# A change to a kernel

A Trainium2 kernel in raw Bass. Each change is traced through the code before it is run; then its result is given, and at the end why.

## The inputs

From the reference program:

~~~python
D_MODEL = 1024
BATCH = 1
SEQ = 512
DEPTH = 1
CHUNK = 64
ATT_HEADS = 16
ATT_KV_HEADS = 2
ATT_HEAD_DIM = 64
ATT_GROUP = ATT_HEADS // ATT_KV_HEADS
WINDOW = 128
WINDOW_CHUNKS = WINDOW // CHUNK
ATT_Q_W = ATT_HEADS * ATT_HEAD_DIM
ATT_KV_W = ATT_KV_HEADS * ATT_HEAD_DIM
DN_HEADS = 8
DN_KEY_DIM = 128
DN_VAL_DIM = 128
DN_QK_W = DN_HEADS * DN_KEY_DIM
DN_V_W = DN_HEADS * DN_VAL_DIM
CONV_K = 4
CONV_W = 2 * DN_QK_W + DN_V_W
N_BRANCHES = 2
IN_SPLITS = (ATT_Q_W, ATT_KV_W, ATT_KV_W, CONV_W, DN_HEADS, DN_HEADS, DN_V_W, N_BRANCHES * D_MODEL)
IN_COLS = sum(IN_SPLITS)
D_FF = 4 * D_MODEL
EPS = 1e-6
NEG_BIG = -1e30
kernel_name = "hybrid_swa_sink_gated_deltanet_block"
_drawn_inputs = setup_inputs
def setup_inputs(seed: int = 0) -> dict:
    key = jax.random.key(seed)
    ks = jax.random.split(key, 16)
    f32 = jnp.float32
    def normal(k, shape, scale):
        return jax.random.normal(k, shape, f32) * scale
    x = normal(ks[0], (BATCH, SEQ, D_MODEL), 1.0)
    norm_mix_w = 1.0 + normal(ks[1], (DEPTH, D_MODEL), 0.02)
    w_in = normal(ks[2], (DEPTH, D_MODEL, IN_COLS), D_MODEL ** -0.5)
    b_gate = normal(ks[3], (DEPTH, N_BRANCHES * D_MODEL), 0.02)
    attn_sinks = normal(ks[4], (DEPTH, ATT_HEADS), 0.5)
    conv_w = normal(ks[5], (DEPTH, CONV_K, CONV_W), CONV_K ** -0.5)
    a_log = jnp.log(jax.random.uniform(ks[6], (DEPTH, DN_HEADS), f32, 1.0, 16.0))
    dt = jnp.exp(jax.random.uniform(ks[7], (DEPTH, DN_HEADS), f32, math.log(1e-3), math.log(1e-1)))
    dt_bias = dt + jnp.log(-jnp.expm1(-dt))
    dn_norm_w = 1.0 + normal(ks[8], (DEPTH, DN_VAL_DIM), 0.02)
    w_branch_attn = normal(ks[9], (DEPTH, ATT_Q_W, D_MODEL), ATT_Q_W ** -0.5)
    w_branch_delta = normal(ks[10], (DEPTH, DN_V_W, D_MODEL), DN_V_W ** -0.5)
    w_out = normal(ks[11], (DEPTH, D_MODEL, D_MODEL), D_MODEL ** -0.5)
    norm_mlp_w = 1.0 + normal(ks[12], (DEPTH, D_MODEL), 0.02)
    w_mlp_up = normal(ks[13], (DEPTH, D_MODEL, D_FF), D_MODEL ** -0.5)
    w_mlp_down = normal(ks[14], (DEPTH, D_FF, D_MODEL), 0.5 * D_FF ** -0.5)
    final_norm_w = 1.0 + normal(ks[15], (D_MODEL,), 0.02)
    return {"x": x, "norm_mix_w": norm_mix_w, "w_in": w_in, "b_gate": b_gate,
            "attn_sinks": attn_sinks, "conv_w": conv_w, "a_log": a_log, "dt_bias": dt_bias,
            "dn_norm_w": dn_norm_w, "w_branch_attn": w_branch_attn,
            "w_branch_delta": w_branch_delta, "w_out": w_out, "norm_mlp_w": norm_mlp_w,
            "w_mlp_up": w_mlp_up, "w_mlp_down": w_mlp_down, "final_norm_w": final_norm_w}
def setup_inputs(seed=0):
    import zlib
    import numpy as np
    out = dict(_drawn_inputs(seed))
    spreads = {}
    factors = {'norm_mix_w': 4.726,
     'b_gate': 8.0,
     'attn_sinks': 8.0,
     'dn_norm_w': 8.0,
     'norm_mlp_w': 18.808,
     'final_norm_w': 8.08}
    for name, (base, spread) in spreads.items():
        noise = np.random.default_rng([zlib.crc32(name.encode()), seed]).standard_normal(out[name].shape)
        drawn = base * np.exp(spread * noise) if base else spread * noise
        out[name] = __import__('jax').numpy.asarray(drawn.astype(out[name].dtype))
    for name, factor in factors.items():
        out[name] = (out[name] * factor).astype(out[name].dtype)
    return out
~~~

## The kernel

This version passes the check below. Parts that the changes do not touch are left out, as marked.

~~~python
import math
from contextlib import ExitStack
import concourse.bass as bass
from concourse import mybir
from concourse.alu_op_type import AluOpType as ALU
F32 = mybir.dt.float32
F32R = mybir.dt.float32r
ACT = mybir.ActivationFunctionType
AX_X = mybir.AxisListType.X
P = 128
D = 1024
S = 512
KT = D // P
TT = S // P
C = 64
HD = 64
NH = 8
# ... lines 18 to 21 left out
HALVES = 2
GH = NH // HALVES
# ... lines 24 to 26 left out
COL_GATE = COL_DZ + D
N_CONV, N_DN, N_KV, N_GATE, N_BR, N_OUT, N_UP, N_DOWN = 24, 16, 2, 16, 8, 8, 32, 32
B_CONV = 0
# ... lines 30 to 45 stand in the diff
W0 = YD + 8 * S
(O_KQ, O_KD, O_X, O_T, O_Y, O_LT, O_INT, O_L, O_VTOK, O_R, O_VN, O_S, O_O, O_END) = (
    W0 + 1024 * k for k in (0, 2, 4, 5, 6, 7, 8, 9, 10, 11, 12, 13, 14, 15))
O_GATES = W0
O_P, O_PT, O_QS = W0 + 8192, W0 + 9216, W0 + 10240
O_KVS, O_KVT, O_VT2 = W0 + 11264, W0 + 12032, W0 + 13760
O_YATT = QKV + 16 * S
O_XN, O_PROW, O_JUNK0 = W0, W0 + 5120, W0 + 6144
O_X1, O_FW, O_JUNK1 = W0 + 8192, W0 + 12288, W0 + 4096
O_CONST = O_END
O_PT_PAR = O_CONST + 128 * len(CONSTS)
O_SMALL = O_PT_PAR + 128
ARENA = O_SMALL + 512
def build(nc, x, norm_mix_w, w_in, b_gate, attn_sinks, conv_w, a_log, dt_bias, dn_norm_w,
# ... lines 60 to 62 left out
    bra_v = w_branch_attn[0].rearrange("(k p) n -> p k n", p=P)
    brd_v = w_branch_delta[0].rearrange("(k p) n -> p k n", p=P)
    up_v = w_mlp_up[0].rearrange("(k p) n -> p k n", p=P)
    x_v = x[0].rearrange("(t p) n -> p t n", p=P)
    out_v = out[0].rearrange("(t p) n -> p t n", p=P)
    with ExitStack() as ctx:
        def sem(name):
            return ctx.enter_context(nc.semaphore(name))
        arena = ctx.enter_context(nc.sbuf_tensor("arena", [P, ARENA], F32))
        raw = ctx.enter_context(nc.sbuf_tensor("raw", [P, RS, D], F32))
        w_hi = ctx.enter_context(nc.sbuf_tensor("w_hi", [P, WS, D], F32R))
        w_lo = ctx.enter_context(nc.sbuf_tensor("w_lo", [P, WS, D], F32R))
        act_hi = ctx.enter_context(nc.sbuf_tensor("act_hi", [P, KT, S], F32R))
        act_lo = ctx.enter_context(nc.sbuf_tensor("act_lo", [P, KT, S], F32R))
        wb_hi = ctx.enter_context(nc.sbuf_tensor("wb_hi", [P, KT * 2 * NH], F32R))
        wb_lo = ctx.enter_context(nc.sbuf_tensor("wb_lo", [P, KT * 2 * NH], F32R))
        ps = ctx.enter_context(nc.psum_tensor("ps", [P, 8, 512], F32))
        def flat(off, n, p0=0, p1=P):
            return arena[p0:p1, off:off + n]
        def grid(off, a, b):
            return arena[:, off:off + a * b].rearrange("p (a b) -> p a b", a=a)
        def heads(bank):
            return ps[:, bank:bank + 2, :].rearrange("p b (h n) -> p (b h) n", n=128)
        qkv = grid(QKV, 24, S)
        yd = grid(YD, NH, S)
        KQ = arena[:, O_KQ:O_KQ + 2048].rearrange("p (h s n) -> p h s n", h=NH, s=2)
        KD = arena[:, O_KD:O_KD + 2048].rearrange("p (h c s n) -> p h c s n", h=NH, c=2, s=2)
        X, T, Y, LT, INT, L, VTOK, R, VN, ST, O = (
            grid(o, NH, 128) for o in (O_X, O_T, O_Y, O_LT, O_INT, O_L, O_VTOK, O_R, O_VN, O_S, O_O))
        EG, VS, TAILK = R, VN, L
        gates = grid(O_GATES, 16, S)
        PR, PT = grid(O_P, 8, 128), grid(O_PT, 8, 128)
# ... lines 95 to 98 left out
        yatt = grid(O_YATT, KT, S)
        xn = grid(O_XN, TT, D)
        x1 = grid(O_X1, TT, D)
# ... lines 102 to 110 left out
        ss, rstd = small(4), small(4)
# ... lines 112 to 121 left out
        eps_c, lnq_c, zero_c = small(1), small(1), small(1)
# ... lines 123 to 125 left out
        prow = flat(O_PROW, 128)
        bd_rows = arena[0:2 * NH, YD:YD + S]
        def mat(name, n=NH):
# ... lines 129 to 159 stand in the diff
        block = ctx.enter_context(nc.Block())
        @block.sync
        def _(sp):
            def load(b, i, src):
# ... lines 164 to 168 left out
                if len(src.shape) == 3:
                    dst = dst.rearrange("p (k n) -> p k n", k=KT)
# ... lines 171 to 184 stand in the diff
            load(1, 0, cols(w_in_v, COL_CONV + 128))
            sp.dma_start(alog, a_log[0:1, :].to_broadcast([P, NH])).then_inc(small_in, 16)
            sp.dma_start(dtb, dt_bias[0:1, :].to_broadcast([P, NH])).then_inc(small_in, 16)
            sp.dma_start(dnw, dn_norm_w.rearrange("a p -> p a")).then_inc(small_in, 16)
# ... lines 189 to 194 left out
            with sp.Fori(0, TT) as t:
                for k, c in enumerate((COL_DZ, COL_DZ + 128, COL_Q, COL_Q + 128)):
                    load(B_DN + k, t, cols(w_in_v, t * 256 + c))
            load(B_KV, 0, cols(w_in_v, COL_K))
            load(B_KV + 1, 0, cols(w_in_v, COL_V))
# ... lines 200 to 206 stand in the diff
            sp.wait_ge(ya_ok, S // C)
            sp.dma_start(x1[:, :, :], x_v[:, :, :]).then_inc(x_again, 16)
# ... lines 209 to 223 left out
        def _(pool):
            def lo(b, i=0):
                pool.wait_ge(w_hi_ok, b + WS * i + 1)
                pool.tensor_tensor(w_lo[:, b % WS, :], raw[:, b % RS, :], w_hi[:, b % WS, :].bitcast(F32),
                                   ALU.subtract).then_inc(w_ok, 1)
# ... lines 229 to 242 left out
            with pool.Fori(0, S // P) as s:
                for c in range(2):
                    pool.wait_ge(rden_ok, s * 2 + (c + 1))
# ... lines 246 to 254 stand in the diff
                m = None
# ... lines 256 to 272 stand in the diff
                    a = [h[:, slot, 128 * t:128 * t + 128] for h in (act_hi, act_lo)]
# ... lines 274 to 303 stand in the diff
                    block_f(WS + k, i)
            pe.wait_ge(g_ok, 1)
            pe.matmul(ps[:, 3, 0:32], const["tri"], dec, start=True, stop=True)
# ... lines 307 to 313 stand in the diff
                        m = pe.matmul(ps[:, 2 + 2 * n + g, :], const["ones"],
                                      (X, T)[n][:, GH * g:GH * g + GH, :], start=True, stop=True)
                    m.then_inc(ss_mm, 1)
                pe.wait_ge(g_now_ok, t + 1)
                for h in range(NH):
# ... lines 319 to 332 stand in the diff
                for h in range(NH):
                    m = pe.transpose(heads(2)[:, h, :], VS[:, h, :], const["ident"])
                m.then_inc(vt_mm, 1)
                for h in range(NH):
                    m = pe.transpose(heads(4)[:, h, :], KQ[:, h, 0, :], const["ident"])
                m.then_inc(kt_mm, 1)
                pe.wait_ge(l_ok, t + 1)
                pe.wait_ge(eg_ok, t + 1)
# ... lines 341 to 346 stand in the diff
                        if lv == 0:
                            pe.wait_ge(lt_ok, t + 1)
                            pe.wait_ge(x0_ok, t + 1)
                            pe.wait_ge(vtok_ok, t + 1)
                        else:
                            pe.wait_ge(x_upd, t * 8 + (2 * lv - 1 + g))
                        for h in range(GH * g, GH * g + GH):
# ... lines 354 to 359 stand in the diff
                            pe.wait_ge(t0_ok, t + 1)
# ... lines 361 to 375 stand in the diff
                    p0 = C * c
# ... lines 377 to 393 left out
                    for g in range(HALVES):
# ... lines 395 to 399 left out
                        for h in range(GH * g, GH * g + GH):
# ... lines 401 to 407 stand in the diff
                m.then_inc(on_mm, 1)
                pe.wait_ge(yd_ok, t * 2 + 2)
# ... lines 410 to 420 stand in the diff
                                      qs[c][64 * e:64 * e + 64, 2 * r:2 * r + 2, :].rearrange("p a b -> p (a b)"),
                                      kvs[c][64 * e:64 * e + 64, r // 2, :], start=r == 0, stop=True,
                                      skip_group_check=True)
# ... lines 424 to 434 stand in the diff
                    for j in range(2):
                        m = pe.matmul(ps[64 * e:64 * e + 64, 6, 256 * j:256 * j + 256], vt2[c][:, 64 * j:64 * j + 64],
# ... lines 437 to 462 stand in the diff
                    pe.wait_ge(a_ok, i * WS + (40 + k + 1))
                    block_t(B_DOWN + k, i, k, first and k == 0, last and k == WS - 1)
# ... lines 465 to 471 stand in the diff
                act.wait_ge(raw_in[b % RS], i * (16 * WS // RS) + 16 * (b // RS + 1))
# ... lines 473 to 500 stand in the diff
            act.wait_ge(small_in, 4 * 16)
            act.activation(alog, alog, ACT.Exp).then_inc(sm_act, 1)
# ... lines 503 to 521 left out
            with act.Fori(0, TT) as t:
# ... lines 523 to 546 left out
                for c in range(2):
# ... lines 548 to 553 left out
                    for g in range(HALVES):
                        hs = slice(GH * g, GH * g + GH)
# ... lines 556 to 579 left out
            act.wait_ge(yd_ok, 2 * TT)
            for j in range(2):
                act.activation(qkv[:, 4 * j:4 * j + 4, :], qkv[:, 4 * j:4 * j + 4, :], ACT.Silu).then_inc(dz_ok, 1)
# ... lines 583 to 637 stand in the diff
                    apart(act)
                    act.activation(a_t[:, bass.ds(i * WS + k, 1), :].rearrange("p a n -> p (a n)"), ps[:, k % 2, :],
                                   ACT.Relu).then_inc(relu_ok, 1)
# ... lines 641 to 647 stand in the diff
            for k in range(WS):
                squares_hi(k)
            with act.Fori(0, N_DOWN // WS - 1) as i:
                for k in range(WS):
                    hi(B_DOWN + WS + k, i)
# ... lines 653 to 660 stand in the diff
                for k in range(KT):
                    dve.wait_ge(a_hi_ok, done + k + 1)
                    dve.scalar_tensor_tensor(out=act_lo[:, k, :], in0=ps[:, k, :], scalar=par[:, row + k:row + k + 1],
                                             in1=act_hi[:, k, :].bitcast(F32), op0=ALU.mult,
                                             op1=ALU.subtract).then_inc(a_ok, 1)
            def split_lo(done, src):
                for k in range(KT):
                    dve.wait_ge(a_hi_ok, done + k + 1)
                    dve.tensor_tensor(act_lo[:, k, :], src[:, k, :], act_hi[:, k, :].bitcast(F32),
                                      ALU.subtract).then_inc(a_ok, 1)
            dve.memset(eps_c, EPS)
            dve.memset(zero_c, 0.0)
# ... lines 673 to 685 stand in the diff
            dve.wait_ge(small_in, 4 * 16)
            y3, z3 = (a.rearrange("p (t h) -> p t h", h=NH) for a in tmp)
            def rows(a):
# ... lines 689 to 725 left out
            with dve.Fori(0, TT) as t:
# ... lines 727 to 733 left out
                dve.tensor_tensor(L, mat("mask_l"), INT, ALU.subtract).then_inc(darg_ok, 1)
                dve.tensor_tensor(INT, mat("mask_t"), INT, ALU.add).then_inc(darg_ok, 1)
# ... lines 736 to 747 left out
                dve.wait_ge(l_raw, t + 1)
                dve.tensor_tensor(L, L, token_col(beta3), ALU.mult).then_inc(l_ok, 1)
                dve.wait_ge(l_ok, t + 1)
# ... lines 751 to 777 stand in the diff
                    own = slice(C * c, C * c + C)
                    for g in range(HALVES):
                        hs = slice(GH * g, GH * g + GH)
# ... lines 781 to 805 left out
            def attend(n, c, s, first):
                k0 = C if first else 0
                sc = heads(2)[:, :, k0:]
                prk = PR[:, :, k0:]
                w = 128 - k0
                dve.wait_ge(sc_mm, n + 1)
                dve.tensor_reduce(mx, sc, AX_X, ALU.max).then_inc(mx_ok, 1)
                dve.wait_ge(mx_ok, n + 1)
                dve.scalar_tensor_tensor(out=mx, in0=mx, scalar=HD ** -0.5, in1=sinks, op0=ALU.mult,
                                         op1=ALU.max).then_inc(m_ok, 1)
                dve.wait_ge(m_ok, n + 1)
                dve.scalar_tensor_tensor(out=prk, in0=sc, scalar=HD ** -0.5,
                                         in1=mx.unsqueeze(2).to_broadcast([P, 8, w]), op0=ALU.mult,
                                         op1=ALU.subtract).then_inc(pe_ok, 1)
                dve.tensor_tensor(es, sinks, mx, ALU.subtract).then_inc(esd_ok, 1)
                dve.wait_ge(exp_ok, n + 1)
                if first:
                    dve.memset(PR[:, :, 0:C], 0.0)
                dve.tensor_reduce(den, prk, AX_X, ALU.add).then_inc(den_ok, 1)
                dve.wait_ge(es_ok, n + 1)
                dve.wait_ge(den_ok, n * 2 + 1)
                dve.tensor_tensor(den, den, es, ALU.add).then_inc(den_ok, 1)
                dve.wait_ge(den_ok, n * 2 + 2)
                dve.reciprocal(den, den).then_inc(rden_ok, 1)
                for k in range(2):
                    dve.wait_ge(blk_mm, s * WS + (B_GATE + 2 * c + k + 1))
                    dve.tensor_scalar(gates[:, bass.ds(s * WS + (2 * c + k), 1), :].rearrange("p a n -> p (a n)"),
                                      ps[:, k, :], par[:, bass.ds(s * WS + (PR_GATE + 2 * c + k), 1)], None,
                                      ALU.add).then_inc(blk_read, 1)
                dve.wait_ge(pt_mm, n + 1)
                dve.tensor_copy(PT, heads(4)).then_inc(pt_ok, 1)
            dve.wait_ge(sink_ok, 2)
            attend(0, 0, 0, True)
            attend(1, 1, 0, False)
# ... lines 840 to 866 stand in the diff
                for k in range(WS):
                    dve.wait_ge(relu_ok, i * WS + (k + 1))
                    a = a_t[:, bass.ds(i * WS + k, 1), :].rearrange("p a n -> p (a n)")
                    dve.tensor_tensor(a, a, ps[:, k % 2, :], ALU.mult).then_inc(blk_read, 1)
            with dve.Fori(0, N_DOWN // WS) as i:
                for k in range(WS):
# ... lines 873 to 885 stand in the diff
          "w_branch_attn", "w_branch_delta", "w_out", "norm_mlp_w", "w_mlp_up", "w_mlp_down", "final_norm_w"]
def shape_constants(np):
    i, j = np.arange(P)[:, None], np.arange(P)[None, :]
    same = i // C == j // C
# ... lines 890 to 896 stand in the diff
# ... lines 897 to 905 left out
~~~

## The check

Each version is built for the chip and then run in the instruction-level simulator with its race detector on. The run must end, and the outputs must be finite and agree with the reference within bounds. A version can fail by a data race, a semaphore race, a deadlock, NaN or inf, wrong values, a read of memory that it has not written, or a refusal by the build. The simulator fills memory that was never written with NaN and refuses most reads of bytes that still belong to an earlier tile.

## Change 1, to the kernel above

~~~diff
--- before.py
+++ after.py
@@ -30,16 +30,16 @@
 B_DN = B_CONV + N_CONV
 B_KV = B_DN + N_DN
 B_GATE = B_KV + N_KV
-B_BRA = B_GATE + N_GATE
-B_BRD = B_BRA + N_BR
-B_OUT = B_BRD + N_BR
+B_BRD = B_GATE + N_GATE
+B_BRA = B_BRD + N_BR
+B_OUT = B_BRA + N_BR
 B_UP = B_OUT + N_OUT
 B_DOWN = B_UP + N_UP
 B_END = B_DOWN + N_DOWN
 WS = 4
 RS = 2
 PR_CONV, PR_MIX, PR_GATE, PR_MLP = 0, 96, 104, 120
-CONSTS = ["ident", "ones", "tri", "later", "mask_t", "mask_l", "m1", "m1t", "m2", "m4", "m8", "m16", "m32"]
+CONSTS = ["ident", "ones", "tri", "later", "mask_t", "mask_l", "m1", "m2", "m4", "m8", "m16", "m32"]
 LEVELS = ["m2", "m4", "m8", "m16", "m32"]
 QKV = 0
 YD = 24 * S
@@ -129,31 +129,32 @@
             return const[name].unsqueeze(1).to_broadcast([P, n, 128])
         def col(a, n=NH):
             return a.unsqueeze(2).to_broadcast([a.shape[0], n, 128])
-        consts_in, x_in, params_in, small_in, wb_in, x_again, out_sent = map(
-            sem, ["consts_in", "x_in", "params_in", "small_in", "wb_in", "x_again", "out_sent"])
+        x_in = [sem(f"x_in{t}") for t in range(TT)]
+        consts_in, params_in, small_in, wb_in, x_again, out_sent = map(
+            sem, ["consts_in", "params_in", "small_in", "wb_in", "x_again", "out_sent"])
         raw_in = [sem(f"raw_in{i}") for i in range(RS)]
         w_hi_ok, w_ok, blk_mm, blk_read = map(sem, ["w_hi_ok", "w_ok", "blk_mm", "blk_read"])
-        a_hi_ok, a_ok = sem("a_hi_ok"), sem("a_ok")
+        a_hi_ok, a_ok, a_free = sem("a_hi_ok"), sem("a_ok"), sem("a_free")
         par_mm, par_ok, ss_ok, ln_ok, rstd_ok, xn_ok, xt_mm = map(
             sem, ["par_mm", "par_ok", "ss_ok", "ln_ok", "rstd_ok", "xn_ok", "xt_mm"])
         wb_hi_ok, wb_ok, bd_mm, bd_ok, bdt_mm, sm, sm_act, g_ok, gc_mm, gc_ok, gt_ok = map(
             sem, ["wb_hi_ok", "wb_ok", "bd_mm", "bd_ok", "bdt_mm", "sm", "sm_act", "g_ok", "gc_mm", "gc_ok", "gt_ok"])
         conv_tap, conv_ok, eps_ok, sink_ok = sem("conv_tap"), sem("conv_ok"), sem("eps_ok"), sem("sink_ok")
         (sq_ok, ss_mm, lns_ok, rn_ok, g_now_ok, grow_mm, eg_ok, gl_ok, kq_ok, arg_ok, darg_ok, dexp_ok, gram_mm,
-         l_raw, l_ok, int_ok, vs_ok, lt_mm, vt_mm, kt_mm, lt_ok, vtok_ok, y1_ok, x0_ok, y2_ok, t0_ok, kdec_ok,
+         l_raw, l_ok, int_ok, vs_ok, lt_mm, vt_mm, kt_mm, lt_ok, vtok_ok, y1_ok, x0_ok, t0_ok, kdec_ok,
          y_mm, y_ok, xt2_mm, x_upd, t_upd, tb_ok, kdq_ok, kq_mm, r_ok, vn_mm, vn_ok, o_mm, su_mm, s_upd, o_ok,
          osq_ok, oss_ok, oln_ok, ors_ok, on_ok, on_mm, yd_ok, s0_ok) = map(sem, [
             "sq_ok", "ss_mm", "lns_ok", "rn_ok", "g_now_ok", "grow_mm", "eg_ok", "gl_ok", "kq_ok", "arg_ok",
             "darg_ok", "dexp_ok", "gram_mm", "l_raw", "l_ok", "int_ok", "vs_ok", "lt_mm", "vt_mm", "kt_mm",
-            "lt_ok", "vtok_ok", "y1_ok", "x0_ok", "y2_ok", "t0_ok", "kdec_ok", "y_mm", "y_ok", "xt2_mm",
+            "lt_ok", "vtok_ok", "y1_ok", "x0_ok", "t0_ok", "kdec_ok", "y_mm", "y_ok", "xt2_mm",
             "x_upd", "t_upd", "tb_ok", "kdq_ok", "kq_mm", "r_ok", "vn_mm", "vn_ok", "o_mm", "su_mm", "s_upd",
             "o_ok", "osq_ok", "oss_ok", "oln_ok", "ors_ok", "on_ok", "on_mm", "yd_ok", "s0_ok"])
         (dz_ok, ydz_ok, kv_pad, kv_ok, qs_ok, kvs_ok, sc_mm, vw_mm, vw_ok, mx_ok, m_ok, pe_ok, esd_ok, exp_ok,
          es_ok, den_ok, rden_ok, pn_ok, pt_mm, pt_ok, pv_mm, ya_ok) = map(sem, [
             "dz_ok", "ydz_ok", "kv_pad", "kv_ok", "qs_ok", "kvs_ok", "sc_mm", "vw_mm", "vw_ok", "mx_ok", "m_ok",
             "pe_ok", "esd_ok", "exp_ok", "es_ok", "den_ok", "rden_ok", "pn_ok", "pt_mm", "pt_ok", "pv_mm", "ya_ok"])
-        sig_ok, relu_ok, mg_ok, x1_ok, y_add, y_fin, fw_ok = map(
-            sem, ["sig_ok", "relu_ok", "mg_ok", "x1_ok", "y_add", "y_fin", "fw_ok"])
+        sig_ok, relu_ok, mg_ok, rows_mm, x1_ok, y_add, y_fin, fw_ok = map(
+            sem, ["sig_ok", "relu_ok", "mg_ok", "rows_mm", "x1_ok", "y_add", "y_fin", "fw_ok"])
         apart_sem = sem("apart")
         def apart(engine):
             engine.sem_inc(apart_sem, 1)
@@ -171,14 +172,15 @@
                 sp.dma_start(dst, src).then_inc(raw_in[b % RS], 16)
             def cols(view, c):
                 return view[:, :, bass.ds(c, 128)]
-            for t in range(TT):
-                sp.dma_start(xn[:, t, :], x_v[:, t, :]).then_inc(x_in, 16)
+            cflat = arena[:, O_CONST:O_CONST + 128 * len(CONSTS)]
+            for t in range(TT):
+                sp.dma_start(xn[:, t, :], x_v[:, t, :]).then_inc(x_in[t], 16)
+                if t == 1:
+                    sp.dma_start(cflat, shape_consts.rearrange("p a b -> p (a b)")).then_inc(consts_in, 16)
             sp.dma_start(prow[PR_CONV:PR_MIX, :], conv_w[0].rearrange("t (b p) -> (t b) p", p=P)).then_inc(params_in, 16)
             sp.dma_start(prow[PR_MIX:PR_GATE, :], norm_mix_w[0].rearrange("(b p) -> b p", p=P)).then_inc(params_in, 16)
             sp.dma_start(prow[PR_GATE:PR_MLP, :], b_gate[0].rearrange("(b p) -> b p", p=P)).then_inc(params_in, 16)
             sp.dma_start(prow[PR_MLP:P, :], norm_mlp_w[0].rearrange("(b p) -> b p", p=P)).then_inc(params_in, 16)
-            cflat = arena[:, O_CONST:O_CONST + 128 * len(CONSTS)]
-            sp.dma_start(cflat, shape_consts.rearrange("p a b -> p (a b)")).then_inc(consts_in, 16)
             sp.dma_start(wbeta.rearrange("p (k n) -> p k n", k=KT),
                          w_in_v[:, :, COL_BETA:COL_BETA + 2 * NH]).then_inc(wb_in, 16)
             load(0, 0, cols(w_in_v, COL_CONV))
@@ -200,7 +202,7 @@
             with sp.Fori(0, N_GATE // WS) as i:
                 for k in range(WS):
                     load(B_GATE + k, i, cols(w_in_v, i * 512 + (COL_GATE + 128 * k)))
-            for b0, view in ((B_BRA, bra_v), (B_BRD, brd_v)):
+            for b0, view in ((B_BRD, brd_v), (B_BRA, bra_v)):
                 with sp.Fori(0, N_BR // WS) as i:
                     for k in range(WS):
                         load(b0 + k, i, cols(view, i * 512 + 128 * k))
@@ -246,9 +248,9 @@
                     pool.tensor_tensor(PR, PR, col(den), ALU.mult).then_inc(pn_ok, 1)
                     lo(B_GATE + WS + 2 * c, s)
                     lo(B_GATE + WS + 2 * c + 1, s)
-            with pool.Fori(0, (B_END - B_BRA) // WS - 1) as i:
-                for k in range(WS):
-                    lo(B_BRA + WS + k, i)
+            with pool.Fori(0, (B_END - B_BRD) // WS - 1) as i:
+                for k in range(WS):
+                    lo(B_BRD + WS + k, i)
         @block.tensor
         def _(pe):
             def products(out_ap, lhs, rhs, first, last):
@@ -256,17 +258,23 @@
                 for n, (a, b) in enumerate(((0, 0), (0, 1), (1, 0))):
                     m = pe.matmul(out_ap, lhs[a], rhs[b], start=first and n == 0, stop=last and n == 2)
                 return m
-            def block_f(b, i=0, tiles=None):
-                pe.wait_ge(w_ok, b + WS * i + 1)
+            def part_f(b, i, k0, k1, tiles=None, free=False):
                 f = b if b < B_OUT else b - N_OUT
-                if f >= 2:
-                    pe.wait_ge(blk_read, f + WS * i - 1)
-                for k in range(KT):
+                if k0 == 0:
+                    pe.wait_ge(w_ok, b + WS * i + 1)
+                    if f >= 2:
+                        pe.wait_ge(blk_read, f + WS * i - 1)
+                for k in range(k0, k1):
                     w = [h[:, b % WS, 128 * k:128 * k + 128] for h in (w_hi, w_lo)]
                     if tiles is not None:
                         pe.wait_ge(a_ok, tiles + k + 1)
                     m = products(ps[:, f % 2, :], w, (act_hi[:, k, :], act_lo[:, k, :]), k == 0, k == KT - 1)
-                m.then_inc(blk_mm, 1)
+                    if free and k < KT - 1:
+                        m.then_inc(a_free, 1)
+                if k1 == KT:
+                    m.then_inc(blk_mm, 1)
+            def block_f(b, i=0, tiles=None, free=False):
+                part_f(b, i, 0, KT, tiles, free)
             def block_t(b, i, slot, first, last):
                 pe.wait_ge(w_ok, b + WS * i + 1)
                 for t in range(TT):
@@ -274,30 +282,33 @@
                     for n in range(2):
                         w = [h[:, b % WS, 512 * n:512 * n + 512] for h in (w_hi, w_lo)]
                         m = products(ps[:, 2 * t + n, :], a, w, first, last)
+                    if last and t < TT - 1:
+                        m.then_inc(rows_mm, 1)
                 m.then_inc(blk_mm, 1)
             def transposes_in(tiles):
                 for t in range(TT):
                     pe.wait_ge(xn_ok, tiles + t + 1)
                     for k in range(KT):
                         m = pe.transpose(ps[:, k, 128 * t:128 * t + 128], xn[:, t, 128 * k:128 * k + 128], const["ident"])
-                m.then_inc(xt_mm, 1)
+                        if t == TT - 1:
+                            m.then_inc(xt_mm, 1)
             pe.wait_ge(consts_in, 16)
             pe.wait_ge(params_in, 4 * 16)
             pe.transpose(ps[:, 0, 0:128], prow, const["ident"]).then_inc(par_mm, 1)
             pe.wait_ge(par_ok, 1)
             transposes_in(0)
+            block_f(0, 0, 0)
             pe.wait_ge(wb_ok, 1)
-            pe.wait_ge(a_ok, KT)
             for k in range(KT):
                 w = [wb[:, 2 * NH * k:2 * NH * (k + 1)] for wb in (wb_hi, wb_lo)]
                 m = products(ps[0:2 * NH, 2, :], w, (act_hi[:, k, :], act_lo[:, k, :]), k == 0, k == KT - 1)
             m.then_inc(bd_mm, 1)
-            block_f(0)
+            block_f(1)
             pe.wait_ge(bd_ok, 1)
             for t in range(TT):
                 m = pe.transpose(ps[:, 3, 16 * t:16 * t + 16], bd_rows[:, 128 * t:128 * t + 128], const["ident"][0:16, 0:16])
             m.then_inc(bdt_mm, 1)
-            for b in range(1, WS):
+            for b in range(2, WS):
                 block_f(b)
             with pe.Fori(0, N_CONV // WS - 1) as i:
                 for k in range(WS):
@@ -307,7 +318,11 @@
             pe.matmul(ps[:, 4, 0:32], const["later"], dec, start=True, stop=True).then_inc(gc_mm, 1)
             pe.wait_ge(gc_ok, 2)
             pe.wait_ge(s0_ok, 1)
+            def quarter(t, j):
+                part_f(B_DN + j // 4, t, 2 * (j % 4), 2 * (j % 4) + 2)
             with pe.Fori(0, TT) as t:
+                for j in (0, 1, 2):
+                    quarter(t, j)
                 for n in range(2):
                     pe.wait_ge(sq_ok, t * 2 + (n + 1))
                     for g in range(HALVES):
@@ -319,14 +334,16 @@
                     m = pe.matmul(heads(6)[:, h, :], g_now[:, h:h + 1].to_broadcast([P, 128]), const["tri"],
                                   start=h % GH == 0, stop=True, skip_group_check=True)
                 m.then_inc(grow_mm, 1)
-                block_f(B_DN, t)
+                for j in (3, 4, 5):
+                    quarter(t, j)
                 pe.wait_ge(kq_ok, t * 2 + 2)
                 pe.wait_ge(lns_ok, t * 2 + 2)
                 for h in range(NH):
                     m = pe.matmul(ps[:, 2 + h // 2, 256 * (h % 2):256 * (h % 2) + 256], KQ[:, h, 0, :],
                                   KQ[:, h, :, :], start=h % 2 == 0, stop=True, skip_group_check=True)
                 m.then_inc(gram_mm, 1)
-                block_f(B_DN + 1, t)
+                for j in (6, 7, 8):
+                    quarter(t, j)
                 pe.wait_ge(vs_ok, t + 1)
                 pe.wait_ge(l_raw, t + 1)
                 pe.wait_ge(int_ok, t + 1)
@@ -341,6 +358,7 @@
                 for h in range(NH):
                     m = pe.transpose(heads(6)[:, h, :], L[:, h, :], const["ident"])
                 m.then_inc(lt_mm, 1)
+                quarter(t, 9)
                 for lv in range(len(LEVELS)):
                     last = lv == len(LEVELS) - 1
                     for g in range(HALVES):
@@ -354,6 +372,8 @@
                             m = pe.matmul(heads(2)[:, h, :], LT[:, h, :], X[:, h, :], start=h % GH == 0, stop=True,
                                           skip_group_check=True)
                         m.then_inc(y_mm, 1)
+                    if lv in (1, 3):
+                        quarter(t, 10 + lv // 2)
                     for g in range(HALVES):
                         pe.wait_ge(y_ok, t * 10 + (2 * lv + g + 1))
                         if lv == 0:
@@ -361,15 +381,15 @@
                             pe.wait_ge(kdec_ok, t + 1)
                         else:
                             pe.wait_ge(t_upd, t * 10 + (2 * lv - 1 + g))
-                        if not last:
-                            for h in range(GH * g, GH * g + GH):
-                                pe.matmul(heads(4)[:, h, :], T[:, h, :], Y[:, h, :], start=h % GH == 0, stop=True,
-                                          skip_group_check=True)
                         for h in range(GH * g, GH * g + GH):
-                            m = pe.matmul(heads(6)[:, h, :], Y[:, h, :], T[:, h, :], start=h % GH == 0, stop=True,
-                                          skip_group_check=True)
+                            if last:
+                                m = pe.matmul(heads(6)[:, h, :], Y[:, h, :], T[:, h, :], start=h % GH == 0,
+                                              stop=True, skip_group_check=True)
+                            else:
+                                m = pe.matmul(heads(4)[:, h, :], T[:, h, :], Y[:, h, :], start=h % GH == 0,
+                                              stop=True, skip_group_check=True)
                         m.then_inc(xt2_mm, 1)
-                block_f(B_DN + 2, t)
+                quarter(t, 12)
                 pe.wait_ge(tb_ok, t + 1)
                 pe.wait_ge(kdq_ok, t * 4 + 4)
                 for c in range(2):
@@ -401,7 +421,8 @@
                             m = pe.matmul(heads(2)[other, h, :], INT[own, h, p0:p0 + C], VN[own, h, :],
                                           start=False, stop=True, skip_group_check=True)
                         m.then_inc(o_mm, 1)
-                block_f(B_DN + 3, t)
+                for j in (13, 14, 15):
+                    quarter(t, j)
                 pe.wait_ge(on_ok, t + 1)
                 for h in range(NH):
                     m = pe.transpose(heads(2)[:, h, :], O[:, h, :], const["ident"])
@@ -410,11 +431,9 @@
                 pe.wait_ge(s_upd, t * 4 + 4)
             block_f(B_KV)
             block_f(B_KV + 1)
-            def attend(n, c, s, before):
+            def attend(n, c, s, before, last):
                 pe.wait_ge(qs_ok, n + 1)
                 pe.wait_ge(kvs_ok, n + 1)
-                if before:
-                    pe.wait_ge(ya_ok, n)
                 for e in range(2):
                     for r in range(4):
                         m = pe.matmul(ps[:, 2 + e, 128 * r:128 * r + 128],
@@ -424,11 +443,15 @@
                 m.then_inc(sc_mm, 1)
                 pe.transpose(ps[:, 7, 0:128], kvs[c][:, 2, :], const["ident"]).then_inc(vw_mm, 1)
                 block_f(B_GATE + 2 * c, s)
-                block_f(B_GATE + 2 * c + 1, s)
+                second = (B_GATE + 2 * c + 1, s)
+                part_f(*second, 0, 4, None, last)
                 pe.wait_ge(pn_ok, n + 1)
                 for a in range(8):
                     m = pe.transpose(heads(4)[:, a, :], PR[:, a, :], const["ident"])
                 m.then_inc(pt_mm, 1)
+                part_f(*second, 4, 6, None, last)
+                if before:
+                    pe.wait_ge(ya_ok, n)
                 pe.wait_ge(vw_ok, n + 1)
                 pe.wait_ge(pt_ok, n + 1)
                 for e in range(2):
@@ -437,26 +460,30 @@
                                       PT[:, 4 * e + 2 * j:4 * e + 2 * j + 2, :], start=j == 0, stop=True,
                                       skip_group_check=True)
                 m.then_inc(pv_mm, 1)
-            attend(0, 0, 0, False)
-            attend(1, 1, 0, True)
-            with pe.Fori(1, S // P) as s:
+                part_f(*second, 6, 8, None, last)
+            attend(0, 0, 0, False, False)
+            attend(1, 1, 0, True, False)
+            with pe.Fori(1, S // P - 1) as s:
                 for c in range(2):
-                    attend(s * 2 + c, c, s, True)
-            for b0, tiles in ((B_BRA, 8), (B_BRD, 16)):
+                    attend(s * 2 + c, c, s, True, False)
+            attend(6, 0, 3, True, False)
+            attend(7, 1, 3, True, True)
+            for b0, tiles in ((B_BRD, 8), (B_BRA, 16)):
                 for k in range(N_BR):
-                    block_f(b0 + k, 0, tiles if k == 0 else None)
+                    block_f(b0 + k, 0, tiles if k == 0 else None, k == N_BR - 1)
             pe.wait_ge(blk_read, B_OUT)
             for k in range(N_OUT):
                 pe.wait_ge(a_ok, 24 + k + 1)
                 block_t(B_OUT + k, 0, k, k == 0, k == N_OUT - 1)
-            pe.wait_ge(x1_ok, TT)
             transposes_in(TT)
             block_f(B_UP, 0, 32)
             for k in range(1, WS):
                 block_f(B_UP + k)
-            with pe.Fori(0, N_UP // WS - 1) as i:
+            with pe.Fori(0, N_UP // WS - 2) as i:
                 for k in range(WS):
                     block_f(B_UP + WS + k, i)
+            for k in range(WS):
+                block_f(B_UP + N_UP - WS + k, 0, None, k == WS - 1)
             pe.wait_ge(blk_read, B_DOWN - N_OUT)
             def down(i, first=False, last=False):
                 for k in range(WS):
@@ -465,7 +492,16 @@
             down(0, first=True)
             with pe.Fori(1, N_DOWN // WS - 1) as i:
                 down(i)
-            down(N_DOWN // WS - 1, last=True)
+            pe.wait_ge(w_ok, B_END)
+            pe.wait_ge(a_ok, 40 + N_DOWN)
+            for t in range(TT):
+                for k in range(WS):
+                    b = B_END - WS + k
+                    a = [h[:, k, 128 * t:128 * t + 128] for h in (act_hi, act_lo)]
+                    for n in range(2):
+                        w = [h[:, b % WS, 512 * n:512 * n + 512] for h in (w_hi, w_lo)]
+                        m = products(ps[:, 2 * t + n, :], a, w, False, k == WS - 1)
+                m.then_inc(rows_mm, 1)
         @block.scalar
         def _(act):
             def hi(b, i=0):
@@ -473,28 +509,30 @@
                 if b >= WS:
                     act.wait_ge(blk_mm, i * WS + (b - WS + 1))
                 act.activation(w_hi[:, b % WS, :], raw[:, b % RS, :], ACT.Copy).then_inc(w_hi_ok, 1)
-            def row_scales(done):
-                act.wait_ge(ss_ok, done + TT)
-                act.activation(rstd, ss, ACT.Ln, bias=eps_c, scale=1.0 / D).then_inc(ln_ok, 1)
-                act.wait_ge(ln_ok, done // TT + 1)
-                act.activation(rstd, rstd, ACT.Exp, scale=-0.5).then_inc(rstd_ok, 1)
+            def row_scale(done, t, rows, junk):
+                act.activation(junk, rows, ACT.Square, accum_out=ss[:, t:t + 1]).then_inc(ss_ok, 1)
+                act.wait_ge(ss_ok, done + t + 1)
+                act.activation(rstd[:, t:t + 1], ss[:, t:t + 1], ACT.Ln, bias=eps_c, scale=1.0 / D).then_inc(ln_ok, 1)
+                act.wait_ge(ln_ok, done + t + 1)
+                act.activation(rstd[:, t:t + 1], rstd[:, t:t + 1], ACT.Exp, scale=-0.5).then_inc(rstd_ok, 1)
             def norm_hi(done, row):
                 for k in range(KT):
+                    act.wait_ge(xt_mm, done + k + 1)
                     act.activation(act_hi[:, k, :], ps[:, k, :], ACT.Identity,
                                    scale=par[:, row + k:row + k + 1]).then_inc(a_hi_ok, 1)
             act.preload_act_table_set("natural_log_exp_and_others")
             act.wait_ge(eps_ok, 1)
             for t in range(TT):
-                act.wait_ge(x_in, 16 * TT)
-                act.activation(flat(O_JUNK0 + D * t, D), xn[:, t, :], ACT.Square, accum_out=ss[:, t:t + 1]).then_inc(ss_ok, 1)
-            row_scales(0)
-            for b in range(WS):
-                hi(b)
+                act.wait_ge(x_in[t], 16)
+                row_scale(0, t, xn[:, t, :], flat(O_JUNK0 + D * t, D))
+            hi(0)
+            act.wait_ge(par_ok, 1)
+            norm_hi(0, PR_MIX)
+            hi(1)
             act.wait_ge(wb_in, 16)
             act.activation(wb_hi[:, :], wbeta, ACT.Copy).then_inc(wb_hi_ok, 1)
-            act.wait_ge(xt_mm, 1)
-            act.wait_ge(par_ok, 1)
-            norm_hi(0, PR_MIX)
+            hi(2)
+            hi(3)
             act.wait_ge(sm, 3)
             act.activation(tmp[1], tmp[1], ACT.Exp).then_inc(sm_act, 1)
             act.activation(beta3, bd_cols[:, :, 0:NH], ACT.Exp, scale=-1.0).then_inc(sm_act, 1)
@@ -583,55 +621,60 @@
             act.preload_act_table_set("exp_and_others")
             act.wait_ge(blk_read, B_KV + 2)
             queries = arena[:, QKV:QKV + 24 * S].rearrange("p (b s t u q) -> p b s t u q", b=6, s=4, t=4, u=2)
-            def attend(n, c, s):
+            def stage(n, c, s):
                 act.activation(qs[c].rearrange("p (t j) q -> p j t q", j=2),
                                queries[:, 2:4, bass.ds(s, 1), :, c, :].rearrange("p b s t q -> p b (s t) q"),
                                ACT.Copy).then_inc(qs_ok, 1)
                 act.activation(kvs[c], kvt[:, :, bass.ds(n * C, 128)], ACT.Copy).then_inc(kvs_ok, 1)
+            def attend(n, c, s, last=False):
                 act.wait_ge(vw_mm, n + 1)
                 act.activation(vt2[c], ps[:, 7, 0:128], ACT.Copy).then_inc(vw_ok, 1)
                 act.wait_ge(pe_ok, n + 1)
                 act.activation(PR, PR, ACT.Exp).then_inc(exp_ok, 1)
                 act.wait_ge(esd_ok, n + 1)
                 act.activation(es, es, ACT.Exp).then_inc(es_ok, 1)
+                if not last:
+                    stage(n + 1, 1 - c, s + c)
                 hi(B_GATE + WS + 2 * c, s)
+                if last:
+                    act.wait_ge(ydz_ok, 4)
+                    for k in range(KT):
+                        act.wait_ge(a_free, k + 1) if k < KT - 1 else act.wait_ge(blk_mm, B_BRD)
+                        act.activation(act_hi[:, k, :], yd[:, k, :], ACT.Copy).then_inc(a_hi_ok, 1)
                 hi(B_GATE + WS + 2 * c + 1, s)
                 act.wait_ge(pv_mm, n + 1)
                 apart(act)
                 act.activation(yatt[:, :, bass.ds(n * C, C)], ps[:, 6, :].rearrange("p (h q) -> p h q", h=KT),
                                ACT.Copy).then_inc(ya_ok, 1)
-            with act.Fori(0, S // P) as s:
+            stage(0, 0, 0)
+            with act.Fori(0, S // P - 1) as s:
                 for c in range(2):
                     attend(s * 2 + c, c, s)
+            attend(6, 0, 3)
+            attend(7, 1, 3, True)
+            act.wait_ge(blk_read, B_BRD)
+            act.activation(gates[:, 8:16, :], gates[:, 8:16, :], ACT.Sigmoid).then_inc(sig_ok, 1)
+            hi(B_BRD + WS)
+            act.activation(gates[:, 0:8, :], gates[:, 0:8, :], ACT.Sigmoid).then_inc(sig_ok, 1)
+            for k in range(1, N_BR - 1):
+                hi(B_BRD + WS + k)
             act.wait_ge(ya_ok, S // C)
-            act.wait_ge(blk_mm, B_BRA)
             for k in range(KT):
+                act.wait_ge(a_free, 7 + k + 1) if k < KT - 1 else act.wait_ge(blk_mm, B_BRA)
                 act.activation(act_hi[:, k, :], yatt[:, k, :], ACT.Copy).then_inc(a_hi_ok, 1)
-            act.wait_ge(blk_read, B_BRA)
-            act.activation(gates[:, 0:8, :], gates[:, 0:8, :], ACT.Sigmoid).then_inc(sig_ok, 1)
-            hi(B_BRA + WS)
-            act.activation(gates[:, 8:16, :], gates[:, 8:16, :], ACT.Sigmoid).then_inc(sig_ok, 1)
-            for k in range(1, N_BR):
-                hi(B_BRA + WS + k)
-            act.wait_ge(ydz_ok, 4)
-            act.wait_ge(blk_mm, B_BRD)
+            for k in range(N_BR - 1, 2 * N_BR - 1):
+                hi(B_BRD + WS + k)
             for k in range(KT):
-                act.activation(act_hi[:, k, :], yd[:, k, :], ACT.Copy).then_inc(a_hi_ok, 1)
-            for k in range(N_BR):
-                hi(B_BRD + WS + k)
-            act.wait_ge(blk_mm, B_OUT)
-            for k in range(KT):
+                act.wait_ge(a_free, 14 + k + 1) if k < KT - 1 else act.wait_ge(blk_mm, B_OUT)
                 act.wait_ge(mg_ok, k + 1)
                 act.activation(act_hi[:, k, :], gates[:, k, :], ACT.Copy).then_inc(a_hi_ok, 1)
-            for k in range(N_OUT):
-                hi(B_OUT + WS + k)
+            for k in range(2 * N_BR - 1, 2 * N_BR + N_OUT):
+                hi(B_BRD + WS + k)
             act.preload_act_table_set("natural_log_exp_and_others")
             for t in range(TT):
                 act.wait_ge(x1_ok, t + 1)
-                act.activation(flat(O_JUNK1 + D * t, D), x1[:, t, :], ACT.Square, accum_out=ss[:, t:t + 1]).then_inc(ss_ok, 1)
-            row_scales(TT)
-            act.wait_ge(xt_mm, 2)
-            norm_hi(TT, PR_MLP)
+                row_scale(TT, t, x1[:, t, :], flat(O_JUNK1 + D * t, D))
+            norm_hi(KT, PR_MLP)
             with act.Fori(0, N_UP // WS) as i:
                 for k in range(WS):
                     act.wait_ge(blk_mm, i * WS + (B_UP + k + 1))
@@ -641,7 +684,10 @@
                     hi(B_UP + WS + k, i)
             def squares_hi(k, i=0):
                 act.wait_ge(blk_read, i * WS + (B_UP - N_OUT + k + 1))
-                act.wait_ge(blk_mm, i * WS + (B_DOWN + k - WS + 1) if k >= WS else B_DOWN)
+                if k < WS:
+                    act.wait_ge(a_free, 21 + k + 1)
+                else:
+                    act.wait_ge(blk_mm, i * WS + (B_DOWN + k - WS + 1))
                 apart(act)
                 act.activation(act_hi[:, k % WS, :], a_t[:, bass.ds(i * WS + k, 1), :].rearrange("p a n -> p (a n)"),
                                ACT.Copy).then_inc(a_hi_ok, 1)
@@ -653,8 +699,7 @@
                     squares_hi(WS + k, i)
             for t in range(TT):
                 act.wait_ge(y_add, t + 1)
-                act.activation(flat(O_JUNK1 + D * t, D), x1[:, t, :], ACT.Square, accum_out=ss[:, t:t + 1]).then_inc(ss_ok, 1)
-            row_scales(2 * TT)
+                row_scale(2 * TT, t, x1[:, t, :], flat(O_JUNK1 + D * t, D))
         @block.vector
         def _(dve):
             def norm_lo(done, row):
@@ -673,13 +718,13 @@
             dve.memset(lnq_c, LN_Q_SCALE).then_inc(eps_ok, 1)
             dve.wait_ge(par_mm, 1)
             dve.tensor_copy(par, ps[:, 0, 0:128]).then_inc(par_ok, 1)
-            dve.wait_ge(rstd_ok, 1)
-            for t in range(TT):
+            for t in range(TT):
+                dve.wait_ge(rstd_ok, t + 1)
                 dve.tensor_scalar(xn[:, t, :], xn[:, t, :], rstd[:, t:t + 1], None, ALU.mult).then_inc(xn_ok, 1)
+            dve.wait_ge(par_ok, 1)
+            norm_lo(0, PR_MIX)
             dve.wait_ge(wb_hi_ok, 1)
             dve.tensor_tensor(wb_lo[:, :], wbeta, wb_hi[:, :].bitcast(F32), ALU.subtract).then_inc(wb_ok, 1)
-            dve.wait_ge(par_ok, 1)
-            norm_lo(0, PR_MIX)
             dve.wait_ge(bd_mm, 1)
             dve.tensor_copy(bd_rows, ps[0:2 * NH, 2, :]).then_inc(bd_ok, 1)
             dve.wait_ge(bdt_mm, 1)
@@ -751,27 +796,25 @@
                 dve.tensor_tensor(Y, L, mat("m1"), ALU.mult).then_inc(y1_ok, 1)
                 dve.wait_ge(y1_ok, t + 1)
                 dve.tensor_tensor(X, mat("ident"), Y, ALU.subtract).then_inc(x0_ok, 1)
+                dve.wait_ge(x0_ok, t + 1)
+                dve.transpose(T, X).then_inc(t0_ok, 1)
                 dve.wait_ge(kt_mm, t + 1)
                 dve.wait_ge(lt_mm, t + 1)
                 dve.tensor_tensor(TAILK, heads(4), token_col(tail3), ALU.mult).then_inc(kdec_ok, 1)
-                dve.wait_ge(lt_ok, t + 1)
-                dve.wait_ge(x0_ok, t + 1)
-                dve.tensor_tensor(Y, LT, mat("m1t"), ALU.mult).then_inc(y2_ok, 1)
-                dve.wait_ge(y2_ok, t + 1)
-                dve.tensor_tensor(T, mat("ident"), Y, ALU.subtract).then_inc(t0_ok, 1)
                 for lv, name in enumerate(LEVELS):
                     for g in range(HALVES):
                         hs = slice(GH * g, GH * g + GH)
                         dve.wait_ge(y_mm, t * 10 + (2 * lv + g + 1))
-                        if lv == 0 and g == 0:
-                            dve.wait_ge(t0_ok, t + 1)
                         dve.tensor_tensor(Y[:, hs, :], heads(2)[:, hs, :], mat(name, GH), ALU.mult).then_inc(y_ok, 1)
                     for g in range(HALVES):
                         hs = slice(GH * g, GH * g + GH)
                         dve.wait_ge(xt2_mm, t * 10 + (2 * lv + g + 1))
                         if lv < len(LEVELS) - 1:
                             dve.tensor_tensor(X[:, hs, :], X[:, hs, :], heads(4)[:, hs, :], ALU.subtract).then_inc(x_upd, 1)
-                        dve.tensor_tensor(T[:, hs, :], T[:, hs, :], heads(6)[:, hs, :], ALU.subtract).then_inc(t_upd, 1)
+                            dve.wait_ge(x_upd, t * 8 + (2 * lv + g + 1))
+                            dve.transpose(T[:, hs, :], X[:, hs, :]).then_inc(t_upd, 1)
+                        else:
+                            dve.tensor_tensor(T[:, hs, :], T[:, hs, :], heads(6)[:, hs, :], ALU.subtract).then_inc(t_upd, 1)
                 dve.wait_ge(t_upd, t * 10 + 10)
                 dve.tensor_tensor(T, T, token_col(beta3), ALU.mult).then_inc(tb_ok, 1)
                 for c in range(2):
@@ -840,27 +883,27 @@
             with dve.Fori(1, S // P) as s:
                 for c in range(2):
                     attend(s * 2 + c, c, s, False)
+            split_lo(8, yd)
+            dve.wait_ge(sig_ok, 1)
+            for k in range(N_BR):
+                dve.wait_ge(blk_mm, B_BRD + k + 1)
+                dve.tensor_tensor(gates[:, 8 + k, :], gates[:, 8 + k, :], ps[:, k % 2, :], ALU.mult).then_inc(blk_read, 1)
             dve.wait_ge(ya_ok, S // C)
-            split_lo(8, yatt)
-            dve.wait_ge(sig_ok, 1)
+            split_lo(16, yatt)
+            dve.wait_ge(sig_ok, 2)
             for k in range(N_BR):
                 dve.wait_ge(blk_mm, B_BRA + k + 1)
                 dve.tensor_tensor(gates[:, k, :], gates[:, k, :], ps[:, k % 2, :], ALU.mult).then_inc(blk_read, 1)
-            dve.wait_ge(sig_ok, 2)
-            split_lo(16, yd)
-            for k in range(N_BR):
-                dve.wait_ge(blk_mm, B_BRD + k + 1)
-                dve.tensor_tensor(gates[:, 8 + k, :], gates[:, 8 + k, :], ps[:, k % 2, :], ALU.mult).then_inc(blk_read, 1)
-                dve.wait_ge(blk_read, B_BRD + k + 1)
+                dve.wait_ge(blk_read, B_BRA + k + 1)
                 dve.tensor_tensor(gates[:, k, :], gates[:, k, :], gates[:, 8 + k, :], ALU.add).then_inc(mg_ok, 1)
             split_lo(24, gates)
             dve.wait_ge(x_again, 16)
-            dve.wait_ge(blk_mm, B_UP)
-            for t in range(TT):
+            for t in range(TT):
+                dve.wait_ge(rows_mm, t + 1) if t < TT - 1 else dve.wait_ge(blk_mm, B_UP)
                 dve.tensor_tensor(x1[:, t, :], x1[:, t, :], ps[:, 2 * t:2 * t + 2, :].rearrange("p b n -> p (b n)"),
                                   ALU.add).then_inc(x1_ok, 1)
-            dve.wait_ge(rstd_ok, 2)
-            for t in range(TT):
+            for t in range(TT):
+                dve.wait_ge(rstd_ok, TT + t + 1)
                 dve.tensor_scalar(xn[:, t, :], x1[:, t, :], rstd[:, t:t + 1], None, ALU.mult).then_inc(xn_ok, 1)
             norm_lo(32, PR_MLP)
             with dve.Fori(0, N_UP // WS) as i:
@@ -873,13 +916,12 @@
                     dve.wait_ge(a_hi_ok, i * WS + (40 + k + 1))
                     dve.tensor_tensor(act_lo[:, k, :], a_t[:, bass.ds(i * WS + k, 1), :].rearrange("p a n -> p (a n)"),
                                       act_hi[:, k, :].bitcast(F32), ALU.subtract).then_inc(a_ok, 1)
-            dve.wait_ge(blk_mm, B_END)
-            for t in range(TT):
+            dve.wait_ge(fw_ok, 16)
+            for t in range(TT):
+                dve.wait_ge(rows_mm, TT - 1 + t + 1)
                 dve.tensor_tensor(x1[:, t, :], x1[:, t, :], ps[:, 2 * t:2 * t + 2, :].rearrange("p b n -> p (b n)"),
                                   ALU.add).then_inc(y_add, 1)
-            dve.wait_ge(rstd_ok, 3)
-            dve.wait_ge(fw_ok, 16)
-            for t in range(TT):
+                dve.wait_ge(rstd_ok, 2 * TT + t + 1)
                 dve.scalar_tensor_tensor(out=x1[:, t, :], in0=x1[:, t, :], scalar=rstd[:, t:t + 1], in1=fw,
                                          op0=ALU.mult, op1=ALU.mult).then_inc(y_fin, 1)
 INPUTS = ["x", "norm_mix_w", "w_in", "b_gate", "attn_sinks", "conv_w", "a_log", "dt_bias", "dn_norm_w",
@@ -890,7 +932,7 @@
     level = {b: (i // (2 * b) == j // (2 * b)) & (i % (2 * b) >= b) & (j % (2 * b) < b) for b in (1, 2, 4, 8, 16, 32)}
     mats = {"ident": i == j, "ones": np.ones((P, P)), "tri": same & (i <= j), "later": same & (i > j),
             "mask_t": np.where(same & (j >= i), 0.0, NEG), "mask_l": np.where(same & (i > j), 0.0, NEG),
-            "m1": level[1], "m1t": level[1].T, **{f"m{b}": level[b] for b in (2, 4, 8, 16, 32)}}
+            "m1": level[1], **{f"m{b}": level[b] for b in (2, 4, 8, 16, 32)}}
     return np.ascontiguousarray(np.stack([mats[n] for n in CONSTS], axis=1).astype(np.float32))
 def kernel(**inputs):
     import numpy as np
~~~

### Trace

1. The hunks, in order.
 - Constants: `B_BRD` now precedes `B_BRA`; `m1t` leaves `CONSTS`.
 - Semaphores: `x_in` becomes four; `a_free` and `rows_mm` are new; `y2_ok` goes.
 - sync: the constants DMA moves after the second x tile; the branch loads swap.
 - gpsimd: the last `lo` loop is based at `B_BRD`.
 - tensor: `part_f` splits a block over k; `a_free`, `rows_mm` and per-bank `xt_mm` are added; block 0 precedes the beta matmuls; the delta loop uses 16 quarters; levels 0 to 3 drop the `heads(6)` product; `attend` splits the second gate block into 0-4, 4-6 and 6-8; the branches swap; the last down group runs row by row.
 - scalar: per-row norm scales, `hi` reordered, `stage` for the next chunk, `yd` copied early.
 - vector: per-row scaling, `dve.transpose` for T, swapped branches, row-wise tails.
 - `shape_constants` loses `m1t`.

2. Constants. `B_GATE + 16 = B_BRD`, `B_BRA = B_BRD + 8`, and `B_OUT` is unchanged. Loads, `lo`, PE blocks and DVE gate products all take BRD first. The constants area follows `len(CONSTS)`, so it shrinks by one matrix. `mats` and `CONSTS` agree. Closed.

3. Start. ACT waits `x_in[t]` at 16, each semaphore having one DMA. `ss_ok`, `ln_ok` and `rstd_ok` reach t + 1 per row, and DVE waits `rstd_ok, t + 1`. Could block 0 write bank 0 while the norm still reads it? `pe.wait_ge(a_ok, tiles + k + 1)` with tiles 0 and k 0 needs `norm_lo` of bank 0, which itself waited for `norm_hi`. The bank is free. The beta product in bank 2 follows block 0, which waited for all eight `a_ok`. `hi(0)` comes before `norm_hi` on ACT, so `w_ok` 1 can arrive. `xt_mm` rises by 8 per pass, and the second pass uses `norm_hi(KT, ...)` for 9 to 16. Closed.

4. Is `dve.transpose(T, X)` a true transpose? The Trainium skill's VectorE page says that this path transposes 32×32 blocks independently rather than a full 128×128. At the start, X is ident minus the `m1` level, which stays inside 2×2 blocks. Levels m2, m4, m8 and m16 give diagonal blocks of 4, 8, 16 and 32. All cross-block parts are zero, so the block transpose equals the full one. For m32, `last` takes the old form, T minus `Y.T @ T` in `heads(6)`. The values hold.

5. Ordering of X and T. For t = 0, lv = 0, g = 0, the X update raises `x_upd` to 1, DVE waits for 1, and the transpose raises `t_upd` to 1. PE at lv 1, g 0 waits `t_upd` 1 before reading T. At lv 3, g 1 the wait is `x_upd` 8, the total per t. The last level adds two, making `t_upd` 10. TAILK overwrites L only after `lt_mm`, and Y's reader X finished at `x0_ok`. The removed `lt_ok` wait guarded only DVE's read of LT, which is gone; PE still waits for `lt_ok`. Closed.

6. Delta quarters. j = 0..3 covers block 0, and j = 15 ends block 3; every block raises `blk_mm` once. j = 8 now needs block 0 to have been read before the lt transposes. The readers of these delta blocks stand in lines left out, so this place stays undecided.

7. Attention, n = 0, c = 0, s = 0. Before it, `blk_mm` equals `B_GATE`, since all lower blocks have completed. PE issues the scores and `vw_mm`, then `block_f(B_GATE + 2 * c, s)`, so `blk_mm` becomes `B_GATE + 1`. Next comes `part_f(*second, 0, 4, None, last)`. Its end test `if k1 == KT` is false with k1 = 4, so there is no increment. PE then waits `pn_ok` 1.

8. Can `pn_ok` arrive? DVE passes `sc_mm` 1, then max, `pe_ok` and `esd_ok`; ACT gives `exp_ok` and `es_ok`; DVE reaches `rden_ok` 1. gpsimd waits `rden_ok` and multiplies PR with `.then_inc(pn_ok, 1)`. So PE transposes PR, raises `pt_mm` to 1, and runs `part_f(*second, 4, 6, None, last)`, again with no `blk_mm`. With `before` False it goes on to `pe.wait_ge(vw_ok, n + 1)`, met by ACT, and `pe.wait_ge(pt_ok, n + 1)`, which needs 1.

9. Who raises `pt_ok`? Only `dve.tensor_copy(PT, heads(4)).then_inc(pt_ok, 1)`, at the end of DVE's `attend`, which no hunk touches. Ahead of it stands `for k in range(2): dve.wait_ge(blk_mm, s * WS + (B_GATE + 2 * c + k + 1))`. For k = 0 the wait is `B_GATE + 1`, met. For k = 1 it is `B_GATE + 2`, which is the completion of the second gate block.

10. Who takes `blk_mm` to `B_GATE + 2`? Only the `part_f` call with k1 = 8, that is `part_f(*second, 6, 8, None, last)`. It is written after `m.then_inc(pv_mm, 1)`, behind the pt_ok wait on the same PE queue. PE waits for `pt_ok` from DVE, and DVE waits for `blk_mm` from PE. `block_t` also increments `blk_mm`, but much later on that queue. The Trainium skill's PSUM page has matmuls start and complete in program order, and the wait itself holds the queue, so nothing slips past. ACT waits for `pv_mm` 1 and cannot help. In the old code, `block_f(B_GATE + 2 * c + 1, s)` came before the `pn_ok` wait, so DVE's second wait was met. The cycle is closed on every schedule at n = 0.

11. Remaining places. For n = 7, `a_free` rises by 7 and k = 7 uses `blk_mm, B_BRD`; the base offsets 7, 14 and 21 match the three later freed blocks. `stage` gives both `qs_ok` and `kvs_ok` one increment for each of 8 chunks. `rows_mm` gives 3 in the out projection and 4 at the end, against waits of 1 to 3 and 4 to 7. The dropped `x1_ok` wait is covered because `xn_ok` comes from a later DVE instruction than all four adds, and that queue is strict FIFO. No other fault is found here.

12. Weighing. The quarter placement before the lt transposes is undecided from printed lines; if it failed, it would also be a circular wait. The attention cycle is certain and met in the first chunk: PE at `pt_ok` 1, DVE at `blk_mm` `B_GATE + 2`. No data, value or build fault was found ahead of it. The forecast is that the run does not end.

Verdict before the run: it deadlocks (chance of passing: 3 in 100).

### Result

The version deadlocked.

~~~text
DeadlockException: Deadlock detected!
simulate(): machine quiescent with 42 timeline(s) still parked — deadlock:
  core 0 I-1470: parked on SemWait { wait: SyncWait { sync_type: semaphore, id: 209, ant_name: Some("pt_ok"), wait_mode: sem_ge_imm, wait_value: Some(1), wait_reg: None }, receive_overhead_ns: 29 }
  core 0 I-207: parked on SemWait { wait: SyncWait { sync_type: semaphore, id: 113, ant_name: Some("w_ok"), wait_mode: sem_ge_reg, wait_value: None, wait_reg: Some("SP_tmp_204") }, receive_overhead_ns: 0 }
  core 0 I-3615: parked on SemWait { wait: SyncWait { sync_type: semaphore, id: 114, ant_name: Some("blk_mm"), wait_mode: sem_ge_reg, wait_value: None, wait_reg: Some("Activation_tmp_3612") }, receive_overhead_ns: 8 }
[cut]
~~~

## Trying a fix

Step 10 named this cycle: I-1470, waiting for `pt_ok` 1, is its PE side. I-3615 is ACT waiting for `blk_mm`, likely in `hi`. The cut message shows no DVE line. Copying PT between the two gate reads frees PE and keeps the split.

~~~diff
--- before.py
+++ after.py
@@ -872,10 +872,11 @@
                 dve.reciprocal(den, den).then_inc(rden_ok, 1)
                 for k in range(2):
+                    if k == 1:
+                        dve.wait_ge(pt_mm, n + 1)
+                        dve.tensor_copy(PT, heads(4)).then_inc(pt_ok, 1)
                     dve.wait_ge(blk_mm, s * WS + (B_GATE + 2 * c + k + 1))
                     dve.tensor_scalar(gates[:, bass.ds(s * WS + (2 * c + k), 1), :].rearrange("p a n -> p (a n)"),
                                       ps[:, k, :], par[:, bass.ds(s * WS + (PR_GATE + 2 * c + k), 1)], None,
                                       ALU.add).then_inc(blk_read, 1)
-                dve.wait_ge(pt_mm, n + 1)
-                dve.tensor_copy(PT, heads(4)).then_inc(pt_ok, 1)
             dve.wait_ge(sink_ok, 2)
             attend(0, 0, 0, True)
~~~

`pt_mm` needs only the first half of the second gate block and `pn_ok`, so DVE can raise `pt_ok` before waiting for that block. PE then finishes k 6 and 7, and the second read passes. All counts and `blk_read` order stay; PT and banks 4 and 5 remain guarded. The delta loop was passed, but the swapped branches and row-wise tails have not run yet and may hide a second fault. Chance of passing: 83 in 100.

The patched version passed the check.

The run confirms that the patched version ends with right values and no reported race; it was not run on a chip. The patch cures the fault and keeps the split of the second gate block; only that block's DVE read now follows the PT copy. The forecast's "`pt_mm` needs only" is too narrow: the scores and the first gate block also stand ahead of it on PE.

## Why change 1 failed

The rule comes from the code: two queues hang when each holds a wait ahead of the increment that the other needs. Before the change, `block_f(B_GATE + 2 * c + 1, s)` was finished ahead of the `pn_ok` wait, and that order protected the DVE lines that no hunk touched. No schedule escapes, so a chip would hang too (not run).

The trace in hindsight. Steps 7 to 10 decided it, with step 9 finding the DVE order and step 10 the sole source of the second count. One statement in step 10 is false: "ACT waits for `pv_mm` 1". In the failing version `hi(B_GATE + WS + 2 * c + 1, s)` comes first, and its `blk_mm` wait is for `B_GATE + 2`, so ACT parks there. Step 6 rested on left-out lines; its doubt is settled for the simulator, since the run reached attention and the patched version passes with the same quarters. The gpsimd lines that step 8 names are printed; lines 229 to 242, ahead of them on that queue, are left out, but PE parked at `pt_ok`, past its `pn_ok` wait, shows that gpsimd got through them. Step 11 found no second fault, and the run of the patched version showed none.

To carry over. When a change moves an increment behind a wait, as the split of a matmul block does here, list every engine waiting for that increment's count and check that none must pass it before raising, directly or through another engine, the semaphore now waited on.
